# A change to a kernel

A Trainium2 kernel in Tile. Each change is traced through the code before it is run; then its result is given, and at the end why.

## The inputs

From the reference program:

~~~python
D_MODEL = 1024
BATCH = 1
SEQ = 1024
DEPTH = 2
N_MIXERS = 2
N_ATTN_LAYERS = (DEPTH + 1) // 2
N_HGRN_LAYERS = DEPTH // 2
ATTN_HEAD_DIM = 64
ATTN_HEADS = D_MODEL // ATTN_HEAD_DIM
DILATED_PATTERNS = ((128, 1), (512, 4), (2048, 16))
N_GROUPS = len(DILATED_PATTERNS)
ROPE_THETA = 10000.0
HGRN_EXPAND = 128
HGRN_HEADS = D_MODEL // HGRN_EXPAND
HGRN_DK = HGRN_EXPAND
HGRN_DV = D_MODEL // HGRN_HEADS
HGRN_CHUNK = 64
D_FF = 4 * D_MODEL
LN_EPS = 1e-5
RMS_EPS = 1e-6
DEEPNORM_ALPHA = (2 * DEPTH) ** 0.25
DEEPNORM_BETA = (8 * DEPTH) ** -0.25
kernel_name = 'hybrid_dilated_attn_hgrn2_deepnorm'
F32 = jnp.float32
_drawn_inputs = setup_inputs
def setup_inputs(seed: int = 0) -> dict:
    key = jax.random.key(seed)
    ks = jax.random.split(key, 13)
    d_attn_in = N_GROUPS * 3 * ATTN_HEADS * ATTN_HEAD_DIM
    d_attn_out = ATTN_HEADS * ATTN_HEAD_DIM
    d_hgrn_in = 2 * HGRN_HEADS * HGRN_DK + HGRN_HEADS * HGRN_DV
    d_hgrn_out = HGRN_HEADS * HGRN_DV
    nrm = lambda k, shape, scale: jax.random.normal(k, shape, F32) * scale
    return {
        'x': nrm(ks[0], (BATCH, SEQ, D_MODEL), 1.0),
        'attn_w_in': nrm(ks[1], (N_ATTN_LAYERS, D_MODEL, d_attn_in), D_MODEL ** -0.5),
        'attn_w_out': nrm(ks[2], (N_ATTN_LAYERS, d_attn_out, D_MODEL), d_attn_out ** -0.5 * DEEPNORM_BETA),
        'hgrn_w_in': nrm(ks[3], (N_HGRN_LAYERS, D_MODEL, d_hgrn_in), D_MODEL ** -0.5),
        'hgrn_w_out': nrm(ks[4], (N_HGRN_LAYERS, d_hgrn_out, D_MODEL), d_hgrn_out ** -0.5 * DEEPNORM_BETA),
        'hgrn_norm_g': 1.0 + nrm(ks[5], (N_HGRN_LAYERS, d_hgrn_out), 0.02),
        'lb_logits': nrm(ks[6], (DEPTH, HGRN_HEADS * HGRN_DK), 0.1),
        'ln_mix_g': 1.0 + nrm(ks[7], (DEPTH, D_MODEL), 0.02),
        'ln_mix_b': nrm(ks[8], (DEPTH, D_MODEL), 0.02),
        'ln_ffn_g': 1.0 + nrm(ks[9], (DEPTH, D_MODEL), 0.02),
        'ln_ffn_b': nrm(ks[10], (DEPTH, D_MODEL), 0.02),
        'ffn_w_up': nrm(ks[11], (DEPTH, D_MODEL, D_FF), D_MODEL ** -0.5),
        'ffn_w_down': nrm(ks[12], (DEPTH, D_FF, D_MODEL), D_FF ** -0.5 * DEEPNORM_BETA),
    }
def setup_inputs(seed=0):
    import zlib
    import numpy as np
    out = dict(_drawn_inputs(seed))
    spreads = {}
    factors = {'hgrn_norm_g': 60.239, 'lb_logits': 8.0}
    for name, (base, spread) in spreads.items():
        noise = np.random.default_rng([zlib.crc32(name.encode()), seed]).standard_normal(out[name].shape)
        drawn = base * np.exp(spread * noise) if base else spread * noise
        out[name] = __import__('jax').numpy.asarray(drawn.astype(out[name].dtype))
    for name, factor in factors.items():
        out[name] = (out[name] * factor).astype(out[name].dtype)
    return out
~~~

## The kernel

This version passes the check below. Parts that the changes do not touch are left out, as marked.

~~~python
import math
from contextlib import ExitStack
import concourse.bass as bass
import concourse.tile as tile
from concourse import mybir
from concourse.masks import make_identity
from concourse._compat import with_exitstack
F32 = mybir.dt.float32
F32R = mybir.dt.float32r
U8 = mybir.dt.uint8
AF = mybir.ActivationFunctionType
ALU = mybir.AluOpType
AX = mybir.AxisListType
P = 128
D = 1024
S = 1024
NK = D // P
# ... lines 18 to 21 left out
NG = 3
FF = 4096
NFF = FF // P
ALPHA = 4 ** 0.25
LN_EPS = 1e-5
RMS_EPS = 1e-6
CH = 64
# ... lines 29 to 35 stand in the diff
NAHEAD = 8
NSTAY = 4
LATE = 2
LOADUP = 6
SPLITUP = 3
# ... lines 41 to 46 left out
SPLITW = 5
UNIT0 = 3
KEEP = {9: 2, 11: 3, 13: 4, 15: 5, 18: 6}
RESIDENT = 2
MIX = ((20, 21, 21, 24, 25, 30, 31, 32, 33, 33, 34, 35, 35, 36),
# ... lines 52 to 58 stand in the diff
    ctx: ExitStack,
    tc: tile.TileContext,
    x: bass.AP,
    xT: bass.AP,
    w_attn: bass.AP,
# ... lines 64 to 77 left out
    cmask: bass.AP,
    smask: bass.AP,
    bsel: bass.AP,
    out: bass.AP,
):
    nc = tc.nc
    cp = ctx.enter_context(tc.tile_pool(name="cp", bufs=1))
    up = ctx.enter_context(tc.tile_pool(name="up", bufs=NSLOT))
    wp = ctx.enter_context(tc.tile_pool(name="wp", bufs=3))
    sp = ctx.enter_context(tc.tile_pool(name="sp", bufs=4))
    ps = ctx.enter_context(tc.tile_pool(name="ps", bufs=1, space=bass.MemoryType.PSUM))
    dp = ctx.enter_context(tc.tile_pool(name="dp", bufs=1, space=bass.MemoryType.DRAM))
    def U(name, dt=F32):
        return up.tile([P, 1024], dt, name=name, tag="u")
    def bank(tag, name):
        return ps.tile([P, 512], F32, name=name, tag=tag, bufs={"mm": 3, "s": 2, "pt": 2, "o": 1}[tag])
    def small(shape, name, bufs=4, dt=F32):
        return sp.tile(shape, dt, name=name, tag=name, bufs=bufs)
    act = nc.scalar.activation
    class in_order:
        def __init__(self, engines):
            self.engines = engines
        def __enter__(self):
            self.first = len(nc.cur_bb.bb.instructions)
        def __exit__(self, *_):
            before = {}
            for i in list(nc.cur_bb.bb.instructions)[self.first:]:
                if i.engine in self.engines:
                    if i.engine in before:
                        tc.add_manual_dep(i, before[i.engine], mybir.DependencyInfo(
                            mybir.DependencyClass.NoSync, mybir.DependencyReason.DATA), reason="in_order")
                    before[i.engine] = i.name
# ... lines 110 to 118 left out
    def split(raw, hi, lo):
        act(hi, raw, AF.Copy)
        nc.vector.tensor_sub(lo, raw, hi.bitcast(F32))
    def w_load(ap, name):
        raw = U(name + "r")
        nc.sync.dma_start(raw, ap)
        hi = U(name + "h", F32R)
        lo = U(name + "l", F32R)
        split(raw, hi, lo)
        return hi, lo
    class XT:
        def __init__(self, name):
            self.hi = [U(name + "h", F32R) for _ in range(NK // 2)]
            self.lo = [U(name + "l", F32R) for _ in range(NK // 2)]
        def h(self, k, c=slice(0, 512)):
            return self.hi[k // 2][:, (k % 2) * 512 + c.start:(k % 2) * 512 + c.stop]
        def l(self, k, c=slice(0, 512)):
            return self.lo[k // 2][:, (k % 2) * 512 + c.start:(k % 2) * 512 + c.stop]
    def new_xT(half, name):
        return XT(name)
    def proj(w, xs):
        wh = w[0].rearrange("p (k c) -> p k c", c=P)
        wl = w[1].rearrange("p (k c) -> p k c", c=P)
        o = bank("mm", "pmm")
        for k in range(NK):
            nc.tensor.matmul(o, wh[:, k], xs.h(k), start=k == 0, stop=False)
            nc.tensor.matmul(o, wh[:, k], xs.l(k), start=False, stop=False)
            nc.tensor.matmul(o, wl[:, k], xs.h(k), start=False, stop=k == NK - 1)
        return o
    def rows(ps_t, a, w, t, dm, ks, start, stop):
        n = len(ks)
        for i, k in enumerate(ks):
            ah, al = a[k]
            wh, wl = w[k][:2]
            c = slice(dm * 512, dm * 512 + 512)
# ... lines 154 to 160 left out
    def ln_math(z, gB, bB, store=None):
        st = small([P, 2, 6], "lnst")
        for i in range(2):
            nc.vector.bn_stats(st[:, i], z[:, i * 512:(i + 1) * 512])
        mv = small([P, 2], "lnmv")
        nc.vector.bn_aggr(mv, st)
# ... lines 167 to 174 left out
        if store is not None:
            for i in range(2):
                c = slice(i * 512, i * 512 + 512)
# ... lines 178 to 182 left out
    def z_tr(z):
        out_ = []
        for j in range(2):
            pt = bank("pt", "lnpt")
# ... lines 187 to 189 left out
            out_.append(pt)
        return out_
    def put(his, los, src, c, eng=None):
        src = src.rearrange("p (k c) -> p k c", c=P)
        for i in range(2):
            hi = his[i].rearrange("p (k c) -> p k c", c=512)[:, :, c]
            lo = los[i].rearrange("p (k c) -> p k c", c=512)[:, :, c]
            act(hi, src[:, 2 * i:2 * i + 2], AF.Copy)
            (eng or nc.vector).tensor_sub(lo, src[:, 2 * i:2 * i + 2], hi.bitcast(F32))
    def ln_tr(t, z, xs):
        x_ = xs[t // 4]
        c = slice((t % 4) * P, (t % 4) * P + P)
        for j, pt in enumerate(z_tr(z)):
            put(x_.hi[2 * j:2 * j + 2], x_.lo[2 * j:2 * j + 2], pt, c)
    class Fast:
# ... lines 205 to 215 left out
        def keep(self, n, t):
# ... lines 217 to 219 left out
        def add(self, t, z):
            half, c = t // 4, slice((t % 4) * P, (t % 4) * P + P)
# ... lines 222 to 225 left out
            def scratch(n):
                return wp.tile([P, 512], F32, name=f"fs{n}", tag="p" if n % 2 else "pts")
# ... lines 228 to 259 left out
    def parts_of(src, name):
        t = U(name, F32R)
        split(src, t[:, 0:512], t[:, 512:1024])
        return t
    def attention(pre, hc):
# ... lines 265 to 267 left out
        groups = [units[i:i + 2] for i in range(0, len(units), 2)]
# ... lines 269 to 271 left out
        pairs = [[(block(u, 1), block(u, 0)) for u in us] + [(block(us[0], 2), block(us[1], 2))] for us in groups]
        ORDA = (2, 1, 6, 7, 4, 5, 3)
        seq = [(gi, i, j) for gi in range(len(groups)) for i in ORDA for j in range(3)]
        L, R = slice(0, 512), slice(512, 1024)
        xtd = dp.tile([7, 2, P, 2048], F32, name="xtd")
        opT, xr, xc = {}, {}, {}
        def load_x(b, q, cs=(slice(0, 1024),)):
            half, k0 = int(b[1]) - 1, (int(b[0]) - 1) * 2048 + q * 1024
            xr.setdefault(b, []).append(U("x" + b))
# ... lines 281 to 286 left out
        def make_T(i):
# ... lines 288 to 296 left out
            src = xc.pop(src) if src == "T3" or src == "T4" else xc[src] if src in xc else xr[src]
            hi = [U("xh", F32R) for _ in range(2)]
            lo = [U("xl", F32R) for _ in range(2)]
            for q in range(2):
                if i == 2:
                    for c in (L, R):
                        split(src[q][:, c], hi[q][:, c], lo[q][:, c])
                else:
                    split(src[q], hi[q], lo[q])
            return hi, lo
        def keep_T(m):
            for n, part in enumerate(opT[m]):
                for q in range(2):
                    nc.sync.dma_start(xtd[ORDA[m] - 1, n][:, q * 1024:(q + 1) * 1024], part[q].bitcast(F32))
        def get_T(m, n):
            if m >= 7 * len(groups):
# ... lines 313 to 326 left out
        raw, H = {}, {}
        def load_w(n):
            if n >= len(seq):
                return
            gi, i, j = seq[n]
            for half in {1: (0,), 2: (0,), 6: (0, 1), 7: (0, 1), 3: (0, 1), 5: (1,), 4: (1,)}[i]:
                if (gi, j, half) not in raw:
                    raw[gi, j, half] = U("w" + "ab"[half])
                    nc.sync.dma_start(raw[gi, j, half], w_attn[pairs[gi][j][half]])
# ... lines 336 to 340 left out
        def split_w_(n):
            if n >= len(seq):
                return
            gi, i, j = seq[n]
            v = nc.vector
            a = [raw[gi, j, half][:, c] if (gi, j, half) in raw else None for half in (0, 1) for c in (L, R)]
            if i == 6:
                t = U("wc")
                s1, s2 = comb[gi, j] = t[:, L], t[:, R]
# ... lines 350 to 353 left out
            elif i == 4:
                s2 = comb[gi, j][1]
                v.tensor_sub(s2, raw[gi, j, 0][:, R], s2)
            src = a[{2: 1, 1: 0, 7: 2, 4: 3}[i]] if i in (2, 1, 7, 4) else comb[gi, j][0 if i == 5 else 1]
# ... lines 358 to 361 left out
        def low_w(n):
            if n in lows:
                v = nc.vector
                v.tensor_sub(H[n][:, R], lows.pop(n), H[n][:, L].bitcast(F32))
# ... lines 366 to 373 left out
        def constants2():
            selw = wp.tile([P, 512], F32, name="selw", tag="p")[:, :NG * P]
# ... lines 376 to 384 left out
        def rope(e, g, nm):
            rot = U("rot")
            for b4 in range(4):
                o = (b4 ^ 1) * 32
                nc.sync.dma_start(rot[b4 * 32:b4 * 32 + 32, :], e[o:o + 32, :])
            qT = U(nm)
            nc.vector.tensor_mul(cls(qT, g), nat(e, g), nat(cosT, g))
            return qT, (lambda: nc.vector.tensor_mul(rot, rot, sinT),
                        lambda: nc.vector.tensor_add(cls(qT, g), cls(qT, g), nat(rot, g)))
        def pieces(pr, g, qT, kT, vT, og, sS):
            st = {}
            def has_prev(b):
                return (g == 0 and b > 0) or (g == 1 and b % 2 == 1)
            def vtrans():
                vn = U("vn")
                for j in range(2):
                    pt = bank("pt", "vpt")
                    for i in range(4):
                        b = j * 4 + i
                        nc.tensor.transpose(pt[:, i * P:(i + 1) * P], vT[:, b * P:(b + 1) * P], ident)
                    act(vn[:, j * 512:(j + 1) * 512], pt, AF.Copy)
                st["vn"] = vn
            def qk(b0):
                sb = [bank("s", "s").rearrange("p (b k) -> p b k", b=2) for _ in range(2)]
                for j in range(2):
                    b = b0 + j
                    prev = has_prev(b)
                    n = 256 if prev else 128
                    k0 = (b - 1 if prev else b) * P
                    for h in range(2):
                        nc.tensor.matmul(sb[h][:, j, :n], qT[h * HD:(h + 1) * HD, b * P:(b + 1) * P],
                                         kT[h * HD:(h + 1) * HD, k0:k0 + n], start=True, stop=True,
                                         skip_group_check=True)
                for j in range(2):
                    b = b0 + j
                    prev = has_prev(b)
                    n = 256 if prev else 128
                    m = mask[:, 0:256] if prev else (mask[:, 256:384] if g == 2 else mask[:, 128:256])
                    p = wp.tile([P, 2, 256], F32, name="p", tag="p")
                    for h in range(2):
                        nm = sS[:, 0, h, b:b + 1]
                        nc.vector.tensor_tensor_reduce(p[:, h, :n], sb[h][:, j, :n], m, -0.125, 3.0e38,
                                                       op0=ALU.add, op1=ALU.min, accum_out=nm)
                    for h in range(2):
                        act(p[:, h, :n], p[:, h, :n], AF.Exp, bias=sS[:, 0, h, b:b + 1], scale=-1.0,
                            accum_out=sS[:, 1, h, b:b + 1])
                    st["p", b] = p
            def ptr(b):
                p = st.pop(("p", b))
                nb = 2 if has_prev(b) else 1
                pt = bank("pt", "ppt")
                for h in range(2):
                    for i in range(nb):
                        nc.tensor.transpose(pt[:, (h * nb + i) * P:(h * nb + i + 1) * P],
                                            p[:, h, i * P:(i + 1) * P], ident)
                pts = wp.tile([P, 512], F32, name="pts", tag="pts")
                act(pts[:, :2 * nb * P], pt[:, :2 * nb * P], AF.Copy)
                st["pt", b] = pts
            def pv(b):
                if b % 4 == 0:
                    st["o"] = bank("o", "o")
                o = st["o"]
                pts = st.pop(("pt", b))
                nb = 2 if has_prev(b) else 1
                for i in range(nb):
                    kb = b - nb + 1 + i
                    for h in range(2):
                        nc.tensor.matmul(o[h * HD:(h + 1) * HD, (b % 4) * P:(b % 4 + 1) * P],
                                         st["vn"][:, kb * P + h * HD:kb * P + (h + 1) * HD],
                                         pts[:, (h * nb + i) * P:(h * nb + i + 1) * P],
                                         start=i == 0, stop=i == nb - 1, skip_group_check=True)
                if b % 4 == 3:
                    hb = b // 4
                    d = DIL[g]
                    if d == 1:
                        act(og[:, hb * 512:(hb + 1) * 512], o, AF.Copy)
                    else:
                        r = d // 2
                        act(og.rearrange("p (n r) -> p r n", r=d)[:, hb * r:(hb + 1) * r, :],
                            o.rearrange("p (r n) -> p r n", r=r), AF.Copy)
            return [
                [lambda: qk(0), vtrans],
                [lambda: qk(2), lambda: ptr(0), lambda: ptr(1)],
                [lambda: pv(0), lambda: pv(1), lambda: qk(4), lambda: ptr(2), lambda: ptr(3)],
                [lambda: pv(2), lambda: pv(3), lambda: qk(6), lambda: ptr(4), lambda: ptr(5)],
                [lambda: pv(4), lambda: pv(5), lambda: ptr(6), lambda: ptr(7)],
                [lambda: pv(6), lambda: pv(7)],
            ]
        def combine_tr(pr, g, sS, ml):
            pt = bank("pt", "mpt")
            nc.tensor.transpose(pt[:32, 0:P], sS.rearrange("p w a b -> p (w a b)"), ident)
            sr = small([32, P], "sr", 2)
            act(sr, pt[:32, 0:P], AF.Copy)
            yield
            md = mdram[pr, g]
            nc.sync.dma_start(md.rearrange("w h (b q) -> (w h b) q", q=P), sr)
            yield
# ... lines 482 to 490 left out
            yield
        def combine(pr, ml):
# ... lines 493 to 504 left out
            yield
# ... lines 506 to 509 left out
            yield
# ... lines 511 to 513 left out
            fh = wp.tile([P, 512], F32R, name="fh", tag="p")[:16, :NG * P].rearrange("p (g t) -> p g t", t=P)
            fl = wp.tile([P, 512], F32R, name="fl", tag="pts")[:16, :NG * P].rearrange("p (g t) -> p g t", t=P)
            act(fh, l, AF.Copy)
            yield
            v.tensor_sub(fl, l, fh.bitcast(F32))
            yield
            for g in range(NG):
                for i, f in enumerate((fh, fl)):
# ... lines 522 to 524 left out
            yield
        def combine_mul(pr, og, hb):
            c = slice(hb * 512, hb * 512 + 512)
            acc = og[0]
            for g in GORD:
                fb = bank("pt", "fb")
                nc.tensor.matmul(fb, sel[:, g * P:(g + 1) * P], frow[:, c], start=True, stop=True)
                nc.vector.tensor_mul(og[g][:, c], og[g][:, c], fb)
                yield
            nc.vector.tensor_add(og[2][:, c], og[2][:, c], og[1][:, c])
            nc.vector.tensor_add(acc[:, c], acc[:, c], og[2][:, c])
            yield
            if hb:
                if pr < SPILL[0]:
                    nc.sync.dma_start(ond[0, pr], acc)
                    oN.append(ond[0, pr])
                else:
                    oN.append(acc)
            yield
        oN = []
        fill = {}
        def at(slot, f):
            fill.setdefault(slot, []).append(f)
        ep, acc, part = {}, {}, {}
        ml, ogs = {}, {}
# ... lines 550 to 554 left out
        def product(n):
            gi, i, j = seq[n]
            begin, end = i in (2, 1, 5), i in (2, 4, 3)
            if begin:
                acc[j] = bank("mm", "pmm")
            o, w = acc[j], H.pop(n)
            hi, lo = opT[n // 3]
            for k in range(4):
                wh, wl = w[:, k * P:(k + 1) * P], w[:, 512 + k * P:512 + (k + 1) * P]
                c = slice(k % 2 * 512, k % 2 * 512 + 512)
                nc.tensor.matmul(o, wh, hi[k // 2][:, c], start=begin and k == 0, stop=False, skip_group_check=True)
                nc.tensor.matmul(o, wh, lo[k // 2][:, c], start=False, stop=False, skip_group_check=True)
                nc.tensor.matmul(o, wl, hi[k // 2][:, c], start=False, stop=end and k == 3, skip_group_check=True)
            v = nc.vector
            if i == 2:
                ep[gi, j, 0] = U("vT" if j == 2 else "e")
                if j == 2:
                    part[0] = U("vp")
            if i == 6:
                ep[gi, j, 1] = U("vT" if j == 2 else "e")
            dx, dy = (DIL[u[1]] for u in groups[gi]) if j == 2 else (1, 1)
            ex, ey = ep[gi, j, 0], ep.get((gi, j, 1))
# ... lines 577 to 600 left out
        res = {}
        tail = []
        def unit_work(gi, a, base):
            pr, g = groups[gi][a]
            if pr not in ml:
                ml[pr] = small([16, 2, NG, P], "ml", 1)
                ogs[pr] = [None] * NG
            sS = small([P, 2, 2, 8], "stats", 3)
            adds = {}
            def rope_of(t):
                res[a, t], adds[t] = rope(ep.pop((gi, a, 0 if t == 1 else 1)), g, "qT" if t == 0 else "kT")
            def begin():
                ogs[pr][g] = U("og")
                p = pieces(pr, g, res.pop((a, 0)), res.pop((a, 1)), ep.pop((gi, 2, a)), ogs[pr][g], sS)
                for f in p[0]:
                    f()
                work.extend(p[1:])
            work = []
            later = [lambda: [f() for f in work.pop(0)] for _ in range(5)]
            trs = combine_tr(pr, g, sS, ml[pr])
            stats = [lambda: next(trs, None)] * 3
            mix = []
            if g == GORD[-1]:
                steps = combine(pr, ml[pr])
                mix = [lambda: next(steps, None)] * 5
                for hb in range(2):
                    muls = combine_mul(pr, ogs[pr], hb)
                    mix += [lambda muls=muls: next(muls, None)] * (4 + hb)
# ... lines 629 to 634 stand in the diff
        for c in (R, L):
            for j in range(3):
                if (c, j) != (R, 0):
                    first_w(j, c)
            if c == R:
# ... lines 640 to 645 left out
        for n in range(LOADW):
            load_w(n)
        for n in range(SPLITW):
            split_w_(n)
            if n <= SPLITW - 2:
# ... lines 651 to 656 stand in the diff
            if j == 1 and n // 3 >= 5:
                get_T(n // 3 + 2, 0)
            if j == 2 and n // 3 >= 5:
                get_T(n // 3 + 2, 1)
            if n == 11:
                constants()
            if n == 30:
# ... lines 664 to 672 stand in the diff
            if n in KEEP:
                keep_T(KEEP[n])
            product(n)
            for f in fill.pop(n, []):
                f()
            low_w(n + SPLITW - 2)
            split_w_(n + SPLITW)
            if n % 21 == 14:
                last = gi == len(groups) - 1
                base = n + 7
                work = [unit_work(gi, a, base) for a in range(2)]
                for a in range(2):
                    adds, rope_of, core, stats, mix = work[a]
                    steps = [f for t in range(2) for f in (lambda rope_of=rope_of, t=t: rope_of(t),
                                                           lambda adds=adds, t=t: adds[t][0](),
                                                           lambda adds=adds, t=t: adds[t][1]())]
                    if last:
                        both = [lambda f=f: (f[0](), f[1]()) for f in (steps[1:3], steps[4:6])]
                        tail.append(([steps[0], both[0], steps[3], both[1]], core, stats, mix))
                        continue
                    for k, f in zip(ROPES[a], steps):
                        at(base + k, f)
                    for k, f in enumerate(core):
# ... lines 696 to 717 stand in the diff
            self.w, self.raw, self.xo = {}, {}, [None, None]
        def load_w(self, k):
            raw = U("wor")
# ... lines 721 to 741 stand in the diff
            nc.sync.dma_start(raw[:, c], self.w_dram[k][:, c])
            split(raw[:, c], hi[:, c], lo[:, c])
            if dm == 1:
                self.w[k] = (hi, lo)
        def load(self, k, oN, h):
            if k >= SPILL[self.mixer]:
                self.raw[k] = oN[k]
                return
            self.raw[k] = U("onr")
            c = slice(h * 512, h * 512 + 512)
            nc.sync.dma_start(self.raw[k][:, c], oN[k][:, c])
        def split_k(self, k, h):
            if self.xo[h] is None:
                self.xo[h] = new_xT(h, self.name + "o")
            split(self.raw[k][:, h * 512:(h + 1) * 512], self.xo[h].h(k), self.xo[h].l(k))
        def pre(self, oN):
            for k in range(NPRE):
                self.load(k, oN, 0)
# ... lines 760 to 766 stand in the diff
        name = pr.name
        split_k = pr.split_k
        for k in range(NK):
# ... lines 770 to 781 stand in the diff
                zt = U("z")
                nc.sync.dma_start(zt, resid(len(z)))
                z.append(zt)
        load_z(2)
        parts = {}
        total = max(len(fill), 1)
# ... lines 788 to 793 stand in the diff
                    f()
                count[1] += 1
        def stage_a(tiles, ks):
            os = [bank("mm", "pmm") for _ in tiles]
            for k in ks:
                for (t, dm), o in zip(tiles, os):
                    rows(o, a, w, t, dm, (k,), k == ks[0], k == ks[-1])
                    tick()
            for (t, dm), o in zip(tiles, os):
                c = slice(dm * 512, dm * 512 + 512)
                nc.vector.scalar_tensor_tensor(z[t][:, c], z[t][:, c], ALPHA, o, op0=ALU.mult, op1=ALU.add)
                parts[t, dm] = ks
        ahead = [k for k in range(NK)]
        def second(n):
            for _ in range(n):
                if ahead and len(oN) > ahead[0]:
# ... lines 810 to 818 stand in the diff
                pr.load_w(k)
                pr.split_w(k, 1)
            k = len(ks)
            if k < 7 and len(oN) > k and k < len(w):
                pr.raw[k] = oN[k]
                split_k(k, 0)
                ks = ks + [k]
            stage_a([(t, dm)], ks)
            if n >= EARLY[pr.mixer]:
                second(2)
        while len(w) < NK:
            k = len(w)
            pr.load_w(k)
            pr.split_w(k, 1)
# ... lines 833 to 844 stand in the diff
        def fin(t, dms=(0, 1)):
            load_z(t)
            for dm in dms:
                o = bank("mm", "pmm")
                c = slice(dm * 512, dm * 512 + 512)
                old = parts.get((t, dm), [])
                rows(o, a, w, t, dm, [k for k in range(NK) if k not in old], True, True)
                if old:
                    nc.vector.tensor_add(z[t][:, c], o, z[t][:, c])
                else:
                    nc.vector.scalar_tensor_tensor(z[t][:, c], z[t][:, c], ALPHA, o, op0=ALU.mult, op1=ALU.add)
            if 1 in dms:
# ... lines 857 to 870 stand in the diff
        tr(3)
        fin(6, (1,))
        fin(7)
        late = []
        for t in (4, 5, 6, 7):
            late += [None] * LATE + [lambda t=t: tr(t)]
        return xn, late
    def ffn(li, xf, late, res, gB_ap, bB_ap, last, pre=None):
# ... lines 879 to 881 left out
        NP = NFF // 2
        v, g = nc.vector, nc.gpsimd
        L, R = slice(0, 512), slice(512, 1024)
        seq = [(p, i) for p in range(NAHEAD) for i in (1, 2)]
        seq += [(p, i) for p in range(NAHEAD) for i in (6, 5, 7, 4, 3)]
        seq += [(p, i) for p in range(NAHEAD, NP) for i in (1, 6, 2, 7, 5, 4, 3)]
        raw, comb, H = {}, {}, {}
        st = [{} for _ in range(NP)]
        def key(p, half, i):
            return p, half, p < NAHEAD and i < 3
        def load_up(n):
            if n >= len(seq):
                return
            p, i = seq[n]
            if i == 6 and NSTAY <= p < NAHEAD:
                t = st[p]["a"] = U("upa")
# ... lines 898 to 904 left out
        def split_up(n):
            if n >= len(seq):
                return
            p, i = seq[n]
# ... lines 909 to 915 left out
            if i in (6, 7):
                c1 = wp.tile([P, 512], F32, name="wc1", tag="p")
                c2 = wp.tile([P, 512], F32, name="wc2", tag="pts")
# ... lines 919 to 927 left out
        def high_up(p, i, src):
            t = H[p, i] = U("H", F32R)
            act(t[:, L], src, AF.Copy)
            lows.append((t, src))
        lows = []
        def low_up():
            while lows:
                t, src = lows.pop(0)
                v.tensor_sub(t[:, R], src, t[:, L].bitcast(F32))
        def pair_tile(p, name):
            if name not in st[p]:
                st[p][name] = U("up" + name)
            return st[p][name][:, L], st[p][name][:, R]
        def acc(p, i):
            n = "A" if i < 3 else "B" if i in (6, 7) else "D" if i == 4 else "C"
            if n not in st[p]:
                even = ("mm", "mm", "mm")
                odd = ("s", "s", "o")
                tags = odd if p % 2 else even
                st[p][n] = bank("mm" if p < NAHEAD and n == "A" else tags["ABCD".index(n) % 3], "pup")
            return st[p][n]
# ... lines 949 to 955 left out
        def product_up(n):
            p, i = seq[n]
            o, w, b = acc(p, i), H.pop((p, i)), NB[i - 1]
            begin, end = i in (1, 6, 5, 4), i in (2, 7, 4, 3)
            for k in range(4):
                wh, wl = w[:, k * P:(k + 1) * P], w[:, 512 + k * P:512 + (k + 1) * P]
                nc.tensor.matmul(o, wh, xf.h(b, k), start=begin and k == 0, stop=False, skip_group_check=True)
                nc.tensor.matmul(o, wh, xf.l(b, k), start=False, stop=False, skip_group_check=True)
                nc.tensor.matmul(o, wl, xf.h(b, k), start=False, stop=end and k == 3, skip_group_check=True)
# ... lines 965 to 977 left out
            elif i == 7:
                u3, c22 = pair_tile(p, "c")
                v.tensor_add(u3, o, p1)
                if p < NAHEAD:
                    v.tensor_add(c22, st[p]["C"], u3)
# ... lines 983 to 999 left out
        def sum_up(n):
            for f, o_, a_, b_, p, name in [sums.pop(0) for _ in range(min(n, len(sums)))]:
                f(o_, a_, b_)
                store(p, name, o_)
        ORD = (1, 6, 7, 5, 4, 2)
        PASS = ((0, 1), (2,), (3,))
        steps = [(i, j, (0, 1, 2, 3)) for i in ORD for j in range(NP)]
# ... lines 1007 to 1112 left out
        def mix(t, c, other):
# ... lines 1114 to 1117 left out
        def tr(t):
            if xn[t // 4] is None:
                xn[t // 4] = new_xT(t // 4, f"f{li}n")
            ln_tr(t, z[t], xn)
# ... lines 1122 to 1200 left out
        order = in_order((mybir.EngineType.PE, mybir.EngineType.DVE, mybir.EngineType.SP, ))
# ... lines 1202 to 1219 left out
        order = in_order(())
# ... lines 1221 to 1231 left out
    def hgrn_consts():
# ... lines 1233 to 1239 left out
        mx = c8("mx")
# ... lines 1241 to 1297 left out
    def hgrn(xs, late, consts, pre, gw):
# ... lines 1299 to 1304 left out
        order, loaded, prefetch = gw.order, gw.loaded, gw.prefetch
        def head_pieces(hd, kd, kd2, qd, vT, dec, oNt):
            st = {}
# ... lines 1308 to 1323 left out
            def kv(j):
# ... lines 1325 to 1328 left out
                for c in cs:
                    r = slice((c % 2) * CH, (c % 2) * CH + CH)
                    t = c // 2
                    nc.tensor.matmul(kb[c % 2][:, (t % 4) * P:(t % 4 + 1) * P], st["k2n"][r, t * P:(t + 1) * P],
                                     st["vn"][r, t * P:(t + 1) * P], start=True, stop=True, skip_group_check=True)
# ... lines 1334 to 1341 left out
            def state(c):
                return st["S"][c // 8][:, (c % 8) * P:(c % 8 + 1) * P]
            def omat(j):
                o = bank("o" if j == 0 else "s", "ho")
                for i in range(4):
                    t = j * 4 + i
                    cs = slice(i * P, (i + 1) * P)
                    nc.tensor.matmul(o[:, cs], aTs[j][:, cs], st["vn"][:, t * P:(t + 1) * P],
# ... lines 1350 to 1355 left out
                sq = wp.tile([P, 512], F32, name="sq", tag="p")
# ... lines 1357 to 1366 left out
                on = wp.tile([P, 512], F32, name="on", tag="pts")
                nc.vector.tensor_mul(on.rearrange("p (t e) -> p t e", e=P), o.rearrange("p (t e) -> p t e", e=P),
                                     w[:, 3].unsqueeze(2).broadcast_to([P, 4, P]))
                st["on", j] = on
            def otr(j):
                on = st.pop(("on", j))
                pt = bank("pt", "opt")
                for i in range(4):
                    nc.tensor.transpose(pt[:, i * P:(i + 1) * P], on[:, i * P:(i + 1) * P], ident)
# ... lines 1376 to 1378 left out
            return [
                [lambda: trans(vT, "vn"), lambda: amat(0), lambda: amat(1), lambda: trans(kd2, "k2n")],
# ... lines 1381 to 1386 left out
        oN = []
# ... lines 1388 to 1390 left out
        for hd in range(8):
# ... lines 1392 to 1399 left out
            for t, h in slots:
# ... lines 1401 to 1405 left out
                if bi == len(order) - 1 and h == 1 and hd:
                    pre(oN)
# ... lines 1408 to 1411 left out
                if pend:
                    for f in pend.pop(0):
                        f()
                if late:
                    late.pop(0)()
# ... lines 1417 to 1454 left out
            oNt = U("oN")
            oN.append(ond[1, hd] if hd < SPILL[1] else oNt)
            new = head_pieces(hd, cur["kd"], cur["kd2"], cur["qd"], e[2], cur["dec"], oNt)
            pend = [(pend[i] if i < len(pend) else []) + new[i] for i in range(len(new))]
        return oN, pend
    ond = dp.tile([2, NK, P, S], F32, name="ond")
    hds = [dp.tile([7, NFF // 2, P, 512], F32, name=f"hd{i}") for i in range(2)]
    p1d = dp.tile([2, NAHEAD, P, 512], F32, name="p1d")
    x1d = dp.tile([S, D], F32, name="x1d")
    x3d = dp.tile([S, D], F32, name="x3d")
# ... lines 1465 to 1479 stand in the diff
    import numpy as np
    f = np.float32
    half = HD // 2
    inv = (f(10000.0) ** (-np.arange(half, dtype=f) * f(2.0 / HD))).astype(f)
    ang = inv[:, None] * np.arange(S, dtype=f)[None, :]
# ... lines 1485 to 1502 left out
def _arrays(inputs):
    import numpy as np
    i = {k: np.asarray(v) for k, v in inputs.items()}
    def cols(w):
        n = w.shape[-1] // P
        return w.reshape(NK, P, n, P).transpose(2, 1, 0, 3).reshape(n, P, NK * P)
    x = i["x"][0]
    xt = x.T.reshape(NK, P, 2, 512).transpose(2, 1, 0, 3).reshape(2, P, NK * 512)
    arr = {
# ... lines 1512 to 1514 left out
        "w_attn_out": i["attn_w_out"][0].reshape(NK, P, D),
        "w_hgrn": cols(i["hgrn_w_in"][0]),
        "w_hgrn_out": i["hgrn_w_out"][0].reshape(NK, P, D),
# ... lines 1518 to 1543 left out
~~~

## The check

Each version is built for the chip and then run in the instruction-level simulator with its race detector on. The run must end, and the outputs must be finite and agree with the reference within bounds. A version can fail by a data race, a semaphore race, a deadlock, NaN or inf, wrong values, a read of memory that it has not written, or a refusal by the build. The simulator fills memory that was never written with NaN and refuses most reads of bytes that still belong to an earlier tile. Tile gives a tile its slot at its first write; tiles of one tag take their slots in the order in which the code first writes them, while other ready work may be reordered; a deadlock over slots is found when the kernel is built. The race detector takes semaphore waits and drains, with what follows from them, as order. Queue order serves between TensorE's matmuls and transposes, except in the row-tile case below; on another engine it does not order a compute instruction's write after an earlier compute instruction's read, whatever the distance. It also counts as data races, when nothing orders them, two engines on one PSUM bank and 32-partition quadrant, reads included; two matmuls from different row tiles of one tiling mode into one bank and quadrant; and two Pool instructions in which different Q7 cores both read or both write the same 16 partitions, the cores being counted from each operand's start partition. A wait on an engine's compute instruction covers its earlier compute instructions. Most reads of SBUF or PSUM bytes last written under another tensor's name are refused, padding included.

## Change 1, to the kernel above

~~~diff
--- before.py
+++ after.py
@@ -29,7 +29,8 @@
 NCH = S // CH
 NSLOT = 50
 NPRE = 2
-PREA = 3
+PREA = 6
+PINSP = 228
 SPILL = (6, 5)
 NKA = (6, 7)
 EARLY = (2, 0)
@@ -52,7 +53,12 @@
        (30, 31, 33, 34, 35, 37, 38, 39, 41, 41, 42, 42, 42, 43))
 STATS = ((12, 13, 15), (21, 22, 24))
 ROPES = ((-5, -3, -3, -1, 1, 2), (5, 7, 7, 9, 11, 11))
-ROPES0 = ((-5, -2, -1, 2), (-4, 0, 1, 4))
+MIX0 = (20, 21, 21, 22, 23, 25, 26, 27, 27, 28, 29, 30, 30, 31)
+ROPES0 = ((-5, -2, -2, 0), (-4, -1, -1, 0))
+TCORE = ((3, 9, 15, 21, 27, 33), (6, 12, 18, 24, 30, 36))
+TROPE = (1, 5)
+TSTATS = ((25, 26, 30), (28, 29, 33))
+TMIX = (38, 40, 41, 43, 44, 48, 49, 50, 51, 52, 53, 54, 55, 55)
 OFFS = ((1, 3, 5, 7, 9, 11), (10, 12, 14, 16, 18, 20))
 @with_exitstack
 def trunk_kernel(
@@ -629,6 +635,7 @@
             return adds, rope_of, [begin] + later, stats, mix
         order = in_order((mybir.EngineType.PE, mybir.EngineType.DVE))
         order.__enter__()
+        queue = in_order((mybir.EngineType.SP,))
         load_x("21", 0, (L, R))
         first_w(0, R)
         load_x("21", 1, (L, R))
@@ -651,6 +658,8 @@
                 low_w(n)
         for n in range(len(seq)):
             gi, i, j = seq[n]
+            if n == PINSP:
+                queue.__enter__()
             load_w(n + LOADW)
             if j == 0 and n // 3 < 6:
                 get_T(n // 3 + 1, 1)
@@ -664,9 +673,9 @@
                 constants2()
             if n == 36:
                 hc.append(hgrn_consts())
-            if n == len(seq) - 2 * PREA - 3:
+            if n == len(seq) - 3 * PREA - 4:
                 early = pre(oN)
-            if n >= len(seq) - 2 * PREA - 1:
+            if n >= len(seq) - 3 * PREA - 4:
                 next(early, None)
             if n == 0:
                 get_T(2, 0)
@@ -696,22 +705,27 @@
                         at(base + UNIT0 + OFFS[a][k], f)
                     for k, f in zip(STATS[a], stats):
                         at(base + k, f)
-                    for k, f in zip(MIX[a], mix):
+                    for k, f in zip(MIX0 if gi == len(groups) - 2 else MIX[a], mix):
                         at(base + k, f)
                 if last:
                     for a in range(2):
                         for k, f in list(zip(ROPES0[a], tail[a][0])):
-                            if k < -1:
+                            if k < 0:
                                 at(base + k, f)
                                 tail[a][0].remove(f)
-        order.__exit__()
         (ra, ca, sa, _), (rb, cb, sb_, mx) = tail
-        done = [f for n in sorted(fill) for f in fill[n]]
-        mine = [[ra[0]], [rb[0], rb[1]], [ra[1]], [ca[0], rb[2]], [ca[1]], [cb[0]], [ca[2]], [cb[1]], [ca[3]], [cb[2]],
-                [ca[4]] + sa, [cb[3]], [ca[5]], [cb[4]] + sb_, [cb[5]], mx[:1], mx[1:3], mx[3:5], [],
-                mx[5:7], mx[7:10], mx[10:]]
-        lists = [done[k:k + 1] + (mine[k] if k < len(mine) else []) for k in range(max(len(done), len(mine)))]
-        return oN, lists
+        events = {}
+        def on(ts, fs):
+            for t, f in zip(ts, fs):
+                events.setdefault(t, []).append(f)
+        for n in sorted(fill):
+            on([3 * (n - len(seq))] * len(fill[n]), fill[n])
+        on(TROPE, (ra[0], rb[0]))
+        for a, (core, stats) in enumerate(((ca, sa), (cb, sb_))):
+            on(TCORE[a], core)
+            on(TSTATS[a], stats)
+        on(TMIX, mx)
+        return oN, events, (order, queue)
     class Out:
         def __init__(self, w_dram, name, mixer):
             self.w_dram, self.name, self.mixer = w_dram, name, mixer
@@ -721,21 +735,29 @@
             self.w[k] = (U("woh", F32R), U("wol", F32R), raw)
             self.split_w(k, 0)
         def pre_steps(self, oN):
-            for k in range(PREA):
-                self.load(k, oN, 0)
-                raw = U("wor")
-                self.w[k] = (None, None, raw)
-                nc.sync.dma_start(raw[:, :512], self.w_dram[k][:, :512])
-            def steps():
-                for k in range(PREA):
-                    raw = self.w[k][2]
-                    hi, lo = U("woh", F32R), U("wol", F32R)
-                    self.w[k] = hi, lo, raw
-                    split(raw[:, :512], hi[:, :512], lo[:, :512])
-                    yield
-                    self.split_k(k, 0)
-                    yield
-            return steps()
+            for n in range(3 * PREA + 4):
+                k, step = divmod(n, 3)
+                if step == 0 and k < PREA:
+                    self.load(k, oN, 0)
+                    self.load_raw(k)
+                if n >= 4:
+                    k, step = divmod(n - 4, 3)
+                    if step == 1:
+                        self.split_k(k, 0)
+                    else:
+                        self.split_raw(k, step // 2)
+                yield
+        def load_raw(self, k):
+            self.w[k] = (U("wor"),)
+            nc.sync.dma_start(self.w[k][0], self.w_dram[k])
+        def split_raw(self, k, dm):
+            if dm == 0:
+                self.w[k] = (U("woh", F32R), U("wol", F32R)) + self.w[k]
+            hi, lo, raw = self.w[k]
+            c = slice(dm * 512, dm * 512 + 512)
+            split(raw[:, c], hi[:, c], lo[:, c])
+            if dm == 1:
+                self.w[k] = (hi, lo)
         def split_w(self, k, dm):
             hi, lo, raw = self.w[k]
             c = slice(dm * 512, dm * 512 + 512)
@@ -760,7 +782,7 @@
                 self.load_w(k)
             for k in range(NPRE):
                 self.split_k(k, 0)
-    def outproj_ln(pr, oN, fill, resid, gB_ap, bB_ap, keep):
+    def outproj_ln(pr, oN, fill, orders, resid, gB_ap, bB_ap, keep):
         a = {}
         w = pr.w
         xo = pr.xo
@@ -770,12 +792,13 @@
             a[k] = (lambda t, k=k: xo[t // 4].h(k, slice((t % 4) * P, (t % 4) * P + P)),
                     lambda t, k=k: xo[t // 4].l(k, slice((t % 4) * P, (t % 4) * P + P)))
         nka = NKA[pr.mixer]
-        for k in range((PREA, NPRE)[pr.mixer], nka):
-            pr.load(k, oN, 0)
-            pr.load_w(k)
-            split_k(k, 0)
-        for k in range(nka):
-            pr.split_w(k, 1)
+        if not orders:
+            for k in range(NPRE, nka):
+                pr.load(k, oN, 0)
+                pr.load_w(k)
+                split_k(k, 0)
+            for k in range(nka):
+                pr.split_w(k, 1)
         z = []
         def load_z(t):
             while len(z) <= min(t, 7):
@@ -788,6 +811,11 @@
         count = [0, 0]
         ticks = 3 * nka + 5 * 7
         def tick():
+            if orders:
+                for f in fill.pop(count[0], []):
+                    f()
+                count[0] += 1
+                return
             count[0] += 1
             while fill and count[1] * ticks < count[0] * total:
                 for f in fill.pop(0):
@@ -810,9 +838,32 @@
                     k = ahead.pop(0)
                     pr.load(k, oN, 1)
                     split_k(k, 1)
+        def tail():
+            def on(t, f):
+                fill.setdefault(t, []).append(f)
+            for n, k in enumerate((6, 7)):
+                on(4 + 6 * n, lambda k=k: pr.load_raw(k))
+                for dm in range(2):
+                    on(26 + 12 * n + 2 * dm, lambda k=k, dm=dm: pr.split_raw(k, dm))
+            for k in range(6):
+                on(4 * k, lambda k=k: pr.load(k, oN, 1))
+                on(19 + 3 * k, lambda k=k: split_k(k, 1))
+            for n, k in enumerate((6, 7)):
+                on(32 + 24 * n, lambda k=k: (pr.load(k, oN, 0), split_k(k, 0)))
+                on(34 + 23 * n, lambda k=k: split_k(k, 1))
+            stage_a([(0, 0), (1, 0), (2, 0)], list(range(6)))
+            for t, dm in [(0, 1), (1, 1), (2, 1), (3, 0), (3, 1), (4, 0), (4, 1)]:
+                load_z(max(t, 1) + 1)
+                stage_a([(t, dm)], list(range(6 if t < 3 else 7)))
+            assert not fill, sorted(fill)
+            for o in orders:
+                o.__exit__()
+        if orders:
+            tail()
         ks = list(range(nka))
-        stage_a([(0, 0), (1, 0), (2, 0)], ks)
-        for n, (t, dm) in enumerate([(0, 1), (1, 1), (2, 1), (3, 0), (3, 1)]):
+        if not orders:
+            stage_a([(0, 0), (1, 0), (2, 0)], ks)
+        for n, (t, dm) in enumerate([] if orders else [(0, 1), (1, 1), (2, 1), (3, 0), (3, 1)]):
             load_z(max(t, 1) + 1)
             if n in (1, 3) and len(w) < NK:
                 k = len(w)
@@ -833,12 +884,13 @@
         while fill:
             for f in fill.pop(0):
                 f()
-        for k in range(len(ks), NK):
+        for k in range(len(ks), NK if not orders else 0):
             pr.raw[k] = oN[k]
             split_k(k, 0)
         gB = bcast_rows(gB_ap, "gB")
         bB = bcast_rows(bB_ap, "bB")
-        second(NK)
+        if not orders:
+            second(NK)
         xn = Fast(name + "f")
         def tr(t):
             xn.add(t, z[t])
@@ -857,14 +909,23 @@
                 ln_math(z[t], gB, bB)
                 nc.sync.dma_start(keep[t * P:(t + 1) * P, :], z[t])
         fin(0)
-        fin(4, (0,))
-        fin(1)
-        fin(4, (1,))
-        fin(2)
-        fin(5, (0,))
-        fin(3)
-        tr(0)
-        fin(5, (1,))
+        if orders:
+            fin(1)
+            fin(5, (0,))
+            fin(2)
+            fin(5, (1,))
+            fin(3)
+            tr(0)
+            fin(4)
+        else:
+            fin(4, (0,))
+            fin(1)
+            fin(4, (1,))
+            fin(2)
+            fin(5, (0,))
+            fin(3)
+            tr(0)
+            fin(5, (1,))
         tr(1)
         tr(2)
         fin(6, (0,))
@@ -1465,15 +1526,15 @@
     x5d = dp.tile([S, D], F32, name="x5d")
     pr = Out(w_attn_out, "a", 0)
     hc = []
-    oN, fill = attention(pr.pre_steps, hc)
-    xf, late = outproj_ln(pr, oN, fill, lambda t: x[t * P:(t + 1) * P, :],
+    oN, fill, orders = attention(pr.pre_steps, hc)
+    xf, late = outproj_ln(pr, oN, fill, orders, lambda t: x[t * P:(t + 1) * P, :],
                           ln_mix_g[0], ln_mix_b[0], x1d)
     hc = hc[0]
     gw = GateW()
     xs, late = ffn(0, xf, late, x1d, ln_ffn_g[0], ln_ffn_b[0], False, lambda: gw.prefetch(0))
     pr = Out(w_hgrn_out, "h", 1)
     oN, fill = hgrn(xs, late, hc, pr.pre, gw)
-    xf, late = outproj_ln(pr, oN, fill, lambda t: x3d[t * P:(t + 1) * P, :],
+    xf, late = outproj_ln(pr, oN, fill, None, lambda t: x3d[t * P:(t + 1) * P, :],
                           ln_mix_g[1], ln_mix_b[1], x5d)
     ffn(1, xf, late, x5d, ln_ffn_g[1], ln_ffn_b[1], True)
 def _constants():
~~~

### Trace

1. Diff in order.
 - Constants: `PREA` 3→6, `PINSP = 228`, changed `ROPES0`, new `MIX0`, `TCORE`, `TROPE`, `TSTATS`, `TMIX`.
 - `attention`: an SP `in_order` object `queue`, entered at n = 228. `pre` starts at `len(seq) - 22`. `MIX0` serves group `len(groups) - 2`. The rope filter is now `k < 0`.
 - `order.__exit__()` leaves `attention`, which now returns a dict `events` keyed by tick, plus `(order, queue)`.
 - `Out`: `pre_steps` becomes a 22-step generator, with `load_raw` and `split_raw` (tag "u").
 - `outproj_ln`: `orders` branch, `tick` pops by number, `tail()` runs `stage_a` with events inside and then exits both orders. The `fin` order changes.
 - Calls: the first passes `orders`, the second `None`.

2. Does the generator have the right number of steps? With 12 groups (8 pairs × 3 patterns, two units each), `seq` has 252 entries. Steps run at n = 230..251, which is 22, and `range(3 * PREA + 4)` is 22. Step 0 loads k=0. Step 4 is `split_raw(0, 0)`, step 5 `split_k(0, 0)`, step 6 `split_raw(0, 1)`. Step 21 gives n-4 = 17, k=5, step 2, so `split_raw(5, 1)`. All six weights are split before `stage_a`, and each raw tile is DMA-written before it is read. This closes by count.

3. Does `load(k, oN, 0)` run before `oN[k]` exists? The unit list is left out. If units go pair by pair, pair 5 ends in group 8: base 189, last `MIX[1]` entry 43, so the append falls at n = 232. `load(5)` is step 15, n = 245. Pair 6 ends in group 10: base 231 + 31 = 262, tick 3·10 = 30, and `load(6)` is at tick 32. Pair 7 appends at `TMIX` 55, and `load(7)` is at 56. `combine_mul` for hb=1 needs five calls to reach its append, and `mix` gives it 4+1. This holds on that ordering.

4. Do events outlast the ticks? The first `stage_a` gives 6·3 = 18, three more tiles at 6 give 36, four at 7 give 64. Ticks are 0..63 and the last event is 57, so `assert not fill` holds. Weight 6 is split at 26 and 28 and its x at 32. Its first use, in tile (3,0), is at tick 42. Tile (4,0) starts at 50 and half 1 of the k it uses, 0..6, is split by 34.

5. Ropes: `ROPES0[0]` puts three steps at n = 247, 250, 250, and `ROPES0[1]` at 248, 251, 251. Products i=3 for j=0 and j=1 are n = 249 and 250, before the `rope_of(1)` calls at 250 and 251, since `fill` is popped after `product(n)`. The remaining step of each unit runs at `TROPE` 1 and 5, before `TCORE` 3 and 6. Lines 577–600 are left out, so the evacuation itself cannot be read.

6. What does the moved `__exit__` change? `in_order.__exit__` walks every instruction since `__enter__` and gives each PE and DVE instruction an edge to the one before it on its engine. Before, it ended ahead of the tail, so the tail's PE and DVE work could be reordered. Now the whole tail, through tick 63, is fixed in code order on PE and on DVE. Question: does the interleaving of the two last units fit the slots in that order?

7. Tag "p" has 3 slots (`wp` with `bufs=3`), tag "s" 2, tag "o" 1. Call the last two units A and B. `TCORE` puts A's parts at 3, 9, 15, 21, 27, 33 and B's at 6, 12, 18, 24, 30, 36. The preceding group's second unit has core[4] at n = 252 (tick 0) and core[5] at n = 254 (tick 6). Its `ptr(6)` and `ptr(7)` run at tick 0, so it holds no "p" afterwards.

8. Run it.
 - Tick 3, A `qk(0)`: two "s" banks, then two "p" tiles, p0 and p1. They are released by A's `ptr(0)` and `ptr(1)`, in A's part 1 at tick 9.
 - Tick 6, B `qk(0)`: all four matmuls into two "s" banks. On DVE, b=0 takes the third "p". The `tensor_tensor_reduce` for b=1 is the first write of a fourth "p", so it waits for a release. Until it has read them, B's "s" banks stay held.
 - Tick 9, A part 1 is `[qk(2), ptr(0), ptr(1)]`. PE meets `qk(2)` first; its matmuls need "s" banks, and both are B's.
 - `ptr(0)` stands behind `qk(2)` on PE by the edges of `in_order`.
 So `qk(2)` waits for B's DVE reads, those wait for a "p" slot, the slot waits for `ptr(0)`, and `ptr(0)` waits for `qk(2)`: a cycle.

9. Could one unit alone already meet this, which would make the count suspect? Alone, `qk(2)` takes "s" banks already freed by `qk(0)`, PE goes on to `ptr(0)`, and ACT evacuates; p0 is freed and the fourth "p" proceeds. In the main loop `OFFS` gives A 1..11 and B 10..20: A's last `ptr` is at 9 and B's `qk(0)` at 10, so only one of the two cores holds "p" tiles at once. The count agrees with the passing loop. The cycle needs the new interleaving.

10. A second, independent check on tag "o", one bank. A's `pv(0)` at tick 15 takes it, and the copy after `pv(3)`, in A's part 3 at tick 21, is its last reader. B's `pv(0)` at tick 18 writes a new "o" tile, which cannot get a slot before tick 21's matmuls, and those stand later on PE. That is a cycle again, from PE order and one slot alone. In the old tail, `cb[2]`, `ca[4]`, `cb[3]` overlapped too, but outside `order`, so PE could run `cb[3]`'s matmuls first. That freedom is gone.

11. Remaining places: `fin` covers each (t, dm) once. `parts` leaves [6, 7] for t<3, [7] for t=3 and 4, all eight for 5–7. The second mixer's path keeps `NPRE`. `while fill` meets an empty dict. The "u" total cannot be formed from the printed lines.

12. Weighing: data readiness and tick counts hold where visible. The slot cycles of steps 8 and 10 follow on every schedule, because code order is forced on PE and DVE, and a slot cycle is found when the kernel is built, ahead of any race or value. The forecast is a deadlock over slots, in the interleaved cores of the last two units.

Verdict before the run: it deadlocks (chance of passing: 5 in 100).

### Result

The version deadlocked.

~~~text
DeadlockException: Deadlock detected!
Tile s_9747 (needed by I-9749, InstMatmult from kernel.py::421) is waiting for a slot of tag 's' (without tag= or offset=, a tile's tag is its name) of pool 'ps' (bufs=2); all of that tag's slots are held by s_9703, s_9704.
Tile p_9714 (needed by I-9715, InstCustomDveAnt from kernel.py::432) is waiting for a slot of tag 'p' (without tag= or offset=, a tile's tag is its name) of pool 'wp' (bufs=3); all of that tag's slots are held by p_9653, p_9658, p_9709.
If the tiles on a line above must be live at the same time, raise bufs= for their tag or give some of them another tag.
  line 1601, in kernel: with _tile.TileContext(nc) as tc:
~~~

## Trying a fix

Step 8 found it, and step 10 the same slip on tag "o". `s_9747` is A's `qk(2)` bank, behind B's `s_9703` and `s_9704`; `p_9714` is B's second "p", behind A's `p_9653`, `p_9658` and B's `p_9709`. `TCORE` must stop interleaving the two cores.

~~~diff
--- before.py
+++ after.py
@@ -56,5 +56,5 @@
 MIX0 = (20, 21, 21, 22, 23, 25, 26, 27, 27, 28, 29, 30, 30, 31)
 ROPES0 = ((-5, -2, -2, 0), (-4, -1, -1, 0))
-TCORE = ((3, 9, 15, 21, 27, 33), (6, 12, 18, 24, 30, 36))
+TCORE = ((3, 8, 11, 14, 17, 20), (18, 21, 24, 27, 30, 33))
 TROPE = (1, 5)
 TSTATS = ((25, 26, 30), (28, 29, 33))
~~~

B's `qk(0)` at 18 follows A's last `ptr` at 17, and B's `pv(0)` at 24 follows A's `pv(7)` at 20, as in `OFFS`. A's first `ptr` at 8 follows the earlier unit's `pv(7)` at 6. B's last `qk` at 27 precedes its stats at 28. Tag "u" gains no tile from the shift at any tick, but its total of 50 is not countable from the print, so a hidden slot deadlock is the main risk. Chance of passing: 72 in 100.

The patched version passed the check.

The pass confirms that the last two cores, run almost one after the other in a fixed order (they still overlap from tick 18 to 20), meet no slot cycle; it was not run on a chip. The patch cures the fault and gives up most of the overlap of those cores. "gains no tile from the shift at any tick" is false: within ticks 14 and 27 `pv(3)` has `og` written before `qk(6)` last reads `qT` and `kT`, one tile more than before.

## Why change 1 failed

The rule comes from the code (`in_order`, `bufs`) and the message: a slot must be released by an instruction that the fixed order lets run before the waiter. In the kernel before change 1 `order` ended before the tail, so PE could run a `ptr` ahead of a blocked `qk`; its list put A's `ptr(0)` (`ca[1]`) before B's `qk(0)` (`cb[0]`), but A's `ptr(2)` (`ca[2]`) stood after it and behind `qk(4)`, so that list in a fixed order would have met the same kind of cycle.

On a chip. The build stops while the instructions are being ordered, so no program exists and nothing reaches a chip.

The trace in hindsight. The forecast before the first run was right. Step 8 decided it, resting on step 6's reading of the moved `order.__exit__()`. The message shows the same two waits, with the slot holders that step 8 derived.

Step 3 rested on left-out lines for the unit order, and step 5 named left-out evacuation lines; the first build stopped before the result could bear on step 5.

Step 10's second cycle, on the single "o" bank, is not in the message and was not run alone. It follows from ticks 15, 18 and 21. In the patched version A's last `pv` is at 20 and B's first at 24.

To carry over. When a forced per-engine order is extended over two interleaved units that share pool tags, walk that order and check, for each first write needing a slot, that the last reader of the tile holding it does not stand behind an instruction that itself waits for that write, directly or through another tag's slot.
